# A change to a kernel

A Trainium2 kernel in Tile. Each change is traced through the code before it is run; then its result is given, and at the end why.

## The inputs

From the reference program:

~~~python
D_MODEL = 1024
BATCH = 1
SEQ = 1024
DEPTH = 1
DEC_BATCH = 8
DEC_SEQ = 1
PAST_LEN = 256
PAGE_SIZE = 128
N_HEADS = 16
HEAD_DIM = 64
KV_HEADS = 4
Q_PER_KV = N_HEADS // KV_HEADS
ATTN_SCALE = HEAD_DIM ** -0.5
IDX_HEADS = 8
IDX_DIM = 64
IDX_SCALE = IDX_DIM ** -0.5
IDX_W_SCALE = IDX_HEADS ** -0.5
TOPK_MAX = 256
QBLK = 128
D_SGU = D_MODEL
SGU_GROUPS = 8
SGU_CH = D_SGU // SGU_GROUPS
CHUNK = 128
D_FF = 4 * D_MODEL
PLE_DIM = 256
EPS = 1e-6
IN_SPLITS = (N_HEADS * HEAD_DIM, KV_HEADS * HEAD_DIM, KV_HEADS * HEAD_DIM,
             IDX_HEADS * IDX_DIM, IDX_DIM, IDX_HEADS, D_SGU, D_SGU, D_MODEL, D_MODEL)
IN_WIDTH = sum(IN_SPLITS)
kernel_name = "dsa_gmlp_gated_hybrid_step"
_first_inputs = setup_inputs
_narrow_inputs = setup_inputs
~~~

The reference program's inputs, by name, type and shape:

~~~text
x_prompt: float32 [1, 1024, 1024]
x_sample: float32 [8, 1, 1024]
cache_k: float32 [1, 20, 128, 4, 64]
cache_v: float32 [1, 20, 128, 4, 64]
cache_kidx: float32 [1, 20, 128, 64]
page_table: int32 [8, 2]
p_prompt: float32 [1, 1, 1024, 256]
p_sample: float32 [1, 8, 1, 256]
g_mix: float32 [1, 1024]
w_in: float32 [1, 1024, 6216]
g_q: float32 [1, 64]
g_k: float32 [1, 64]
g_sgu: float32 [1, 1024]
w_s: float32 [1, 8, 128, 128]
b_s: float32 [1, 8, 128]
w_o: float32 [1, 1024, 1024]
g_ffn: float32 [1, 1024]
w_up: float32 [1, 1024, 4096]
w_down: float32 [1, 4096, 1024]
g_ple: float32 [1, 1024]
w_pg: float32 [1, 1024, 1024]
w_p: float32 [1, 256, 1024]
~~~

## The kernel

This version passes the check below. Parts that the changes do not touch are left out, as marked.

~~~python
from contextlib import ExitStack
import concourse.bass as bass
import concourse.tile as tile
from concourse import mybir
from concourse._compat import with_exitstack
from concourse.masks import make_identity
F32 = mybir.dt.float32
F32R = mybir.dt.float32r
I32 = mybir.dt.int32
AF = mybir.ActivationFunctionType
ALU = mybir.AluOpType
PSUM = bass.MemoryType.PSUM
DRAM = bass.MemoryType.DRAM
P = 128
D = 1024
S = 1024
NB = 8
T = S + NB
G = T // 3
KC = D // P
NT = S // P
HQ = 16
HKV = 4
HD = 64
HI = 8
PAST = 256
NPG = 2
LD = PAST + 1
TOPK = 256
TOPK_D = 64
FFB = 8
EPS = 1e-6
NSLOT = 37
BUDGET = {"q": 3000.0, "k": 3000.0, "v": 3000.0, "ga": 3000.0, "vb": 3000.0, "u": 3000.0}
TAKEN = -3.2e38
FUTURE = -3.0e38
BETWEEN = -3.1e38
HIDE = -1e30
GROUPS = [(0, G), (G, 2 * G), (2 * G, 3 * G)]
LATE = [(TOPK, TOPK + (T - TOPK) // 2), (TOPK + (T - TOPK) // 2, T)]
@with_exitstack
def step_kernel(ctx, tc, xT, pT, w_in, w_o, w_up, w_down, w_pg, w_p, gv, gqk, wsT, b_s,
                cache_k, cache_v, cache_ki, pages, yT, kT, kiT, v_nat, vn_nat, vnsT):
    nc = tc.nc
    pe, act, dve, pool, sp = nc.tensor, nc.scalar, nc.vector, nc.gpsimd, nc.sync
    cst = ctx.enter_context(tc.tile_pool(name="cst", bufs=1))
    big = ctx.enter_context(tc.tile_pool(name="slots", bufs=1))
    sml = ctx.enter_context(tc.tile_pool(name="small", bufs=1))
    ps = ctx.enter_context(tc.tile_pool(name="ps", bufs=1, space=PSUM))
    drm = ctx.enter_context(tc.tile_pool(name="drm", bufs=1, space=DRAM))
    ctx.enter_context(tc.manual_schedule())
    def slot(name, shape=(P, T), dt=F32):
        return big.tile(list(shape), dt, name=name, tag="s", bufs=NSLOT)
    def part(name):
        return big.tile([P, G], F32, name=name, tag="part", bufs=3)
    def wide(name, dt=F32):
        return big.tile([P, KC, T], dt, name=name, tag="wide", bufs=1)
    def small(name, shape, dt=F32, bufs=1):
        return sml.tile(list(shape), dt, name=name, tag=name, bufs=bufs)
    def bank(name):
        return ps.tile([P, 512], F32, name=name, tag="mm", bufs=4)
    def bank2(name):
        return ps.tile([P, 1024], F32, name=name, tag="big", bufs=2)
# ... lines 64 to 66 left out
    debt = [0.0]
    def later(n, fn):
        deferred.append([n, fn])
    def pump(ns):
        debt[0] += ns
        while debt[0] > 0 and background:
            try:
                ns = next(background[0])
# ... lines 75 to 84 left out
    def drip():
        if tiny:
            tiny.pop(0)()
    def tick(ns=0.0):
        for gen in list(paced):
            if next(gen, None) is None:
                paced.remove(gen)
        due = []
        for d in deferred:
            d[0] -= 1
            if d[0] <= 0:
                due.append(d)
        for d in due:
            deferred.remove(d)
            d[1]()
        while tiny:
            drip()
        pump(ns)
    def flush():
        while deferred or tiny:
            while tiny:
                drip()
            tick()
# ... lines 108 to 115 left out
    at = [0]
    def load_weight(n):
        if n < len(plan) and n not in raws:
            src, k, _ = plan[n]
            raws[n] = slot("wraw", [P, k, P])
            sp.dma_start(out=raws[n], in_=src)
    def split_weight(n):
        if n < len(plan) and n not in halves:
            load_weight(n)
            _, k, eng = plan[n]
            hi = slot("whi", [P, k, P], F32R)
            lo = slot("wlo", [P, k, P], F32R)
            act.copy(hi, raws[n])
            eng.tensor_tensor(out=lo, in0=raws[n], in1=hi.bitcast(F32), op=ALU.subtract)
            halves[n] = (hi, lo)
    def weight():
        n = at[0]
        at[0] += 1
        split_weight(n)
        if n + 1 != w_in.shape[0]:
            split_weight(n + 1)
        if not n + 1 <= w_in.shape[0] <= n + 2:
            load_weight(n + 2)
        if n + 1 < len(plan) and plan[n + 1][1] < KC:
            split_weight(n + 2)
            load_weight(n + 3)
        return halves.pop(n)
    def dense(A, groups=GROUPS, W=None, base=0):
        hi, lo = W or weight()
        n = len(A[0])
        for a, b in groups:
            p = bank("acc")
            for k in range(n):
                for w, x in ((hi, A[0]), (hi, A[1]), (lo, A[0])):
                    mm(p[:, :b - a], w[:, base + k, :], x[k][:, a:b],
                       start=(k == 0 and w is hi and x is A[0]), stop=(k == n - 1 and w is lo))
            yield a, b, p[:, :b - a]
    def dense_in_step(A, jobs, hook=None):
        n = len(A[0])
        for k in range(n):
            for (hi, lo), groups, outs in jobs:
                for w, x in ((hi, A[0]), (hi, A[1]), (lo, A[0])):
                    for (a, b), p in zip(groups, outs):
                        mm(p[:, :b - a], w[:, k, :], x[k][:, a:b],
                           start=(k == 0 and w is hi and x is A[0]), stop=(k == n - 1 and w is lo))
            if hook:
                hook(k)
        return [[(a, b, p[:, :b - a]) for (a, b), p in zip(groups, outs)] for _, groups, outs in jobs]
    def split_scaled(src, hi, lo, g):
        act.activation(hi, src, AF.Copy, scale=g)
        dve.scalar_tensor_tensor(out=lo, in0=src, scalar=g, in1=hi.bitcast(F32),
                                 op0=ALU.mult, op1=ALU.subtract)
    def inv_rms(sq, n, name, then):
        p = bank2("nst")
        act.activation(p[:, NT:NT + 1], ident[:, 0:1], AF.Copy, scale=0.0)
        def sum_tile(t):
            m = P if t < NT else NB
            mm(p[:m, t:t + 1], sq[:, t * P:t * P + m], ones, start=True, stop=True)
        def power():
            r = small(name, [P, NT + 1])
            dve.tensor_scalar(r, p[:, :NT + 1], 1.0 / n, EPS, op0=ALU.mult, op1=ALU.add)
            pool.tensor_tensor(out=r, in0=r, in1=half[:, :NT + 1], op=ALU.pow)
            then(r, p)
        for t in range(NT + 1):
            tiny.append(lambda t=t: sum_tile(t))
        tiny.append(power)
    def along_tokens(r, q, name):
        R = slot(name)
        p = bank2("rb")
        for t in range(NT):
            pe.transpose(p[:, t * P:(t + 1) * P], r[:, t:t + 1].to_broadcast([P, P]), ident)
        pe.transpose(q[:, 512:512 + NB], r[:NB, NT:NT + 1].to_broadcast([NB, P]), ident[:NB, :NB])
        act.copy(R[:, :S], p)
        act.copy(R[:, S:], q[:, 512:512 + NB])
        return R
    def across(out, col):
        n = col.shape[0]
        mm(out, col.to_broadcast([n, 64]), ident[:n, :n], start=True, stop=True)
# ... lines 194 to 196 left out
    gvt = cst.tile([P, 4, KC], F32, name="gvt")
# ... lines 198 to 203 left out
    gqkt = cst.tile([P, 2], F32, name="gqkt")
    sp.dma_start(out=gqkt, in_=gqk)
    ident = cst.tile([P, P], F32, name="ident")
    make_identity(nc, ident)
    ones = cst.tile([P, 1], F32, name="ones")
    pool.memset(ones, 1.0)
    half = cst.tile([P, 18], F32, name="half")
    pool.memset(half, -0.5)
    pair = cst.tile([P, 2], F32, name="pair")
# ... lines 213 to 234 left out
    X = (xh, xl)
    gq8 = cst.tile([P, 1], F32, name="gq8")
# ... lines 237 to 245 left out
    def index_queries(c, a, b, p):
        q0, q1 = qis[2 * c], qis[2 * c + 1]
        act.copy(q0[0:64, a:b], p[0:64])
        act.copy(q1[64:128, a:b], p[64:128])
        dve.tensor_tensor(out=q0[64:128, a:b], in0=p[0:64], in1=q0[0:64, a:b].bitcast(F32), op=ALU.subtract)
        dve.tensor_tensor(out=q1[0:64, a:b], in0=p[64:128], in1=q1[64:128, a:b].bitcast(F32), op=ALU.subtract)
        if b == T:
            dve.tensor_copy(dqi[:, c, :], p[:, b - a - NB:])
    def input_norm():
        inv_rms(accsq, D, "r_x", lambda r, p: (norm.update(r=r, p=p), later(1, input_norm_along)))
    def input_norm_along():
        norm["R"] = along_tokens(norm["r"], norm["p"], "R_x")
        norm["r2"], norm["r2w"] = small("r2", [P, NT + 1]), small("r2w", [P, NT + 1])
        dve.tensor_tensor(out=norm["r2"], in0=norm["r"], in1=norm["r"], op=ALU.mult)
        dve.tensor_scalar(norm["r2w"], norm["r2"], HI ** -0.5 * HD ** -0.5, None, op0=ALU.mult)
        later(1, index_keys)
        later(2, index_weights)
    def index_keys():
        dve.tensor_tensor(out=kis[0:64, :], in0=kraw[0:64, :], in1=norm["R"][0:64, :], op=ALU.mult)
        sp.dma_start(out=kiT, in_=kis[0:64, :])
        pool.tensor_copy(kid, kis[0:64, S:])
        kih, kil = slot("kih", dt=F32R), slot("kil", dt=F32R)
        key_split.extend([kih, kil])
        act.copy(kih[0:64, :], kis[0:64, :])
        act.copy(kih[64:128, :], kis[0:64, :])
        dve.tensor_tensor(out=kil[0:64, :], in0=kis[0:64, :], in1=kih[0:64, :].bitcast(F32), op=ALU.subtract)
        act.copy(kil[64:128, :], kil[0:64, :].bitcast(F32))
    def index_weights():
        r2w = norm["r2w"]
        p = bank2("wit")
        for t in range(NT):
            pe.transpose(p[:, t * 64:(t + 1) * 64], kraw[64:128, t * P:(t + 1) * P], ident[64:128, 64:128])
        pe.transpose(p[:NB, 512:576], kraw[64:128, S:T], ident[64:128, 64:128])
        dve.tensor_tensor(out=wi[:, :NT, :], in0=p[:, :512].rearrange("p (t c) -> p t c", c=64)[:, :, :HI],
                          in1=r2w[:, :NT].unsqueeze(2).to_broadcast([P, NT, HI]), op=ALU.mult)
        dve.tensor_tensor(out=wi[:NB, NT, :], in0=p[:NB, 512:512 + HI],
                          in1=r2w[:NB, NT:].to_broadcast([NB, HI]), op=ALU.mult)
    at[0] = 2
# ... lines 284 to 288 left out
    for a, b, p in both[1]:
        index_queries(0, a, b, p)
    later(1, input_norm)
    for c in range(1, HI // 2):
        for a, b, p in dense(X, LATE):
# ... lines 294 to 300 left out
    def mask_tile(i):
        L = (i + 1) * P
        if i not in (2, 4):
            return slot("mask", [P, L])
        if not packs:
            packs[0] = slot("mask", [P, 1024])
        return packs[0][:, :L] if i == 2 else packs[0][:, 1024 - L:]
    def score_tiles(tiles):
        behind = None
        n = 0
        for i in tiles:
            L = (i + 1) * P
            mask[i] = m = mask_tile(i)
            for h in range(HI):
# ... lines 315 to 323 left out
                def behind(m=m, rl=rl, h=h, i=i, L=L):
                    if h == 0:
                        dve.tensor_scalar(m, rl, wi[:, i, h:h + 1], None, op0=ALU.mult)
                    else:
                        dve.scalar_tensor_tensor(out=m, in0=rl, scalar=wi[:, i, h:h + 1], in1=m,
                                                 op0=ALU.mult, op1=ALU.add)
                    debt[0] -= 1.1 * L + 60
                    if h == HI - 1:
                        pool.affine_select(out=m[:, L - P:], in_=m[:, L - P:], pattern=[[-1, P]],
                                           compare_op=ALU.is_ge, fill=FUTURE, base=0, channel_multiplier=1)
                        scored.add(i)
                n += 1
                if i > 3 or n % 2 == 0:
                    yield 1
        behind()
        yield 1
    scored = set()
    def take_round(m, rows=P):
        m8 = small("m8", [P, 8], bufs=4)
        dve.max(out=m8[:rows], in_=m)
        return lambda: dve.match_replace(out=m, in_to_replace=m8[:rows], in_values=m, imm_value=TAKEN)
    steps_done = {}
    def left(tiles):
        return TOPK // 4 + 2 - steps_done.get(tiles, 0)
    def take_tiles(tiles):
        while not all(i in scored for i in tiles):
            yield None
        for _ in range(TOPK // 8):
            ns = sum(1.06 * (i + 1) * P + 70 for i in tiles)
            later_ = [take_round(mask[i]) for i in tiles]
            yield ns
            for f in later_:
                f()
            steps_done[tiles] = steps_done.get(tiles, 0) + 2
            yield ns
        for i in tiles:
            dve.tensor_scalar(mask[i], mask[i], BETWEEN, HIDE, op0=ALU.is_gt, op1=ALU.mult)
            done.add(i)
        yield 1500.0
    paced.append(score_tiles(range(2, NT)))
    pairs = [(a, a + 1) for a in range(2, NT, 2)]
    takers = {t: take_tiles(t) for t in pairs}
    background.extend(takers.values())
    msgu_d = drm.tile([P, NT, T], F32, name="msgu_d")
    sga_d = drm.tile([P, NT, T], F32, name="sga_d")
    q_d = drm.tile([P, KC, T], F32, name="q_d")
    ks_d = drm.tile([HKV // 2, P, S], F32, name="ks_d")
    def head_scale(sq, f, then=None):
        env = {}
        def clear():
            env["p"] = bank2("hst")
            act.activation(env["p"][:, 2 * NT:2 * NT + 2], ident[:, 0:2], AF.Copy, scale=0.0)
        def sums():
            for t in range(NT + 1):
                tiny.append(lambda t=t: sum_tile(t))
            tiny.append(factor)
        def sum_tile(t):
            m = P if t < NT else NB
            mm(env["p"][:m, 2 * t:2 * t + 2], sq[:, t * P:t * P + m], pair, start=True, stop=True)
        def factor():
            p = env["p"]
            rb = r2.unsqueeze(2).to_broadcast([P, NT + 1, 2])
            dve.tensor_tensor(out=f, in0=p[:, :2 * NT + 2].rearrange("p (t h) -> p t h", h=2), in1=rb, op=ALU.mult)
            dve.tensor_scalar(f, f, 1.0 / HD, EPS, op0=ALU.mult, op1=ALU.add)
            pool.tensor_tensor(out=f, in0=f, in1=half.rearrange("p (t h) -> p t h", h=2), op=ALU.pow)
        def scale():
            dve.tensor_tensor(out=f, in0=f, in1=r.unsqueeze(2).to_broadcast([P, NT + 1, 2]), op=ALU.mult)
            if then:
                then()
        later(1, clear)
        later(2, sums)
        later(4, scale)
    s_q = small("s_q", [P, HQ // 2, NT + 1, 2])
    dq = small("dq", [P, KC, NB])
    for c in range(KC):
        qc, sq = slot("qc"), slot("sq")
        for a, b, p in dense(X):
            act.copy(qc[:, a:b], p)
            act.activation(sq[:, a:b], p, AF.Square)
            tick(BUDGET["q"])
        sp.dma_start(out=q_d[:, c, :], in_=qc)
        pool.tensor_copy(dq[:, c, :], qc[:, S:])
        head_scale(sq, s_q[:, c])
    dks = [None, None]
    def key_block(c, kr, sq):
        f = small("fk", [P, NT + 1, 2], bufs=2)
        def spread():
            fx = slot("fx", [P, NT, 2, 64])
            dve.tensor_copy(fx, f[:, :NT].unsqueeze(3).to_broadcast([P, NT, 2, 64]))
            def finish():
                pb, pd = bank2("kb"), bank2("kbd")
                for t in range(NT):
                    pe.transpose(pb[:, t * P:(t + 1) * P], fx[:, t].rearrange("p a b -> p (a b)"), ident)
                for h in range(2):
                    across(pd[h * 64:(h + 1) * 64, :NB], f[:NB, NT, h:h + 1])
                ko = slot("ko")
                dve.scalar_tensor_tensor(out=ko[:, :S], in0=kr[:, :S], scalar=gqkt[:, 1:2], in1=pb,
                                         op0=ALU.mult, op1=ALU.mult)
                dve.scalar_tensor_tensor(out=ko[:, S:], in0=kr[:, S:], scalar=gqkt[:, 1:2], in1=pd[:, :NB],
                                         op0=ALU.mult, op1=ALU.mult)
                sp.dma_start(out=kT[c], in_=ko)
                ks = slot("ks")
                act.activation(ks, ko, AF.Copy, scale=gq8)
                dks[c] = small("dks", [P, NB], bufs=2)
                pool.tensor_copy(dks[c], ks[:, S:])
                sp.dma_start(out=ks_d[c], in_=ks[:, :S])
            later(1, finish)
        head_scale(sq, f, spread)
    for c in range(HKV // 2):
        kr, sq = slot("kr"), slot("sq")
        for a, b, p in dense(X):
            act.copy(kr[:, a:b], p)
            act.activation(sq[:, a:b], p, AF.Square)
            tick(BUDGET["k"])
        key_block(c, kr, sq)
    vts = []
    vdec = small("vdec", [NB, HKV * HD])
    def value_block(c, vr):
        p = bank2("vtr")
        for n in range(NT):
            pe.transpose(p[:, n * P:(n + 1) * P], vr[:, n * P:(n + 1) * P], ident)
        vt = slot("vt", [P, NT, P])
        vts.append(vt)
        dve.tensor_tensor(out=vt, in0=p.rearrange("p (n c) -> p n c", c=P),
                          in1=r[:, :NT].unsqueeze(2).to_broadcast([P, NT, P]), op=ALU.mult)
        sp.dma_start(out=v_nat[:S, c * P:(c + 1) * P].rearrange("(n p) c -> p n c", p=P), in_=vt)
        p = bank2("vtd")
        pe.transpose(p[:NB, :P], vr[:, S:], ident)
        dve.tensor_tensor(out=vdec[:, c * P:(c + 1) * P], in0=p[:NB, :P],
                          in1=r[:NB, NT:].to_broadcast([NB, P]), op=ALU.mult)
        if c:
            sp.dma_start(out=v_nat[S:], in_=vdec)
    def project_values():
        for c in range(HKV // 2):
            vr = slot("vr")
            for a, b, p in dense(X):
                act.copy(vr[:, a:b], p)
                tick(BUDGET["v"])
            later(1, lambda c=c, vr=vr: value_block(c, vr))
    od = small("od", [P, KC, NB])
    def decode():
        pt = small("pt", [P, NB * NPG], I32)
        sp.dma_start(out=pt, in_=bass.AP(tensor=pages.tensor, offset=pages.offset, ap=[[0, P], [1, NB * NPG]]))
        io = small("io", [P, 1], I32)
        pool.iota(io, pattern=[[0, 1]], base=0, channel_multiplier=1)
        pf = small("pf", [P, NB * NPG + 1])
        idx = small("idx", [P, NB * NPG], I32)
        def page(out, cache, j):
            pool.indirect_dma_start(out=out, out_offset=None, in_=cache,
                                    in_offset=bass.IndirectOffsetOnAxis(ap=idx[:, j:j + 1], axis=0))
        sel = small("sel", [64, NB, HQ])
        pool.memset(sel, 1.0)
        pool.affine_select(out=sel, in_=sel, pattern=[[-HI, NB], [0, HQ]], compare_op=ALU.is_ge, fill=0.0,
                           base=0, channel_multiplier=1)
        pool.affine_select(out=sel, in_=sel, pattern=[[HI, NB], [0, HQ]], compare_op=ALU.is_ge, fill=0.0,
                           base=HI - 1, channel_multiplier=-1)
        own = small("own", [P, NB])
        pool.memset(own, 1.0)
        pool.affine_select(out=own, in_=own, pattern=[[-HQ, NB]], compare_op=ALU.is_ge, fill=0.0,
                           base=0, channel_multiplier=1)
        pool.affine_select(out=own, in_=own, pattern=[[HQ, NB]], compare_op=ALU.is_ge, fill=0.0,
                           base=HQ - 1, channel_multiplier=-1)
        wd = drm.tile([NB, HI], F32, name="wd")
        sp.dma_start(out=wd, in_=wi[:NB, NT, :])
        wc = small("wc", [NB * HI, 1])
        sp.dma_start(out=wc, in_=wd.rearrange("b (h o) -> (b h) o", o=1))
        yield 1
        yield 1
        dve.tensor_copy(pf[:, :NB * NPG], pt)
        dve.tensor_copy(pf[:, NB * NPG:], io)
        dve.tensor_scalar(idx, pf[:, :NB * NPG], float(P), pf[:, NB * NPG:], op0=ALU.mult, op1=ALU.add)
        kib = slot("kib", [P, NB * NPG, HD])
        zqi = slot("zqi", [64, NB, NB, HI])
        pool.memset(zqi, 0.0)
        for j in range(NB * NPG):
            page(kib[:, j, :], cache_ki, j)
            if j % 2 == 1:
                for h in range(2):
                    b = j // 2
                    pool.tensor_copy(zqi[:, b, b, h::2], dqi[h * 64:(h + 1) * 64, :, b])
                yield 1
        yield 1
        while len(paced) > 1 or deferred:
            yield 1
        p = bank2("dix")
        lg = p[:, :512]
        kbs = {}
        kb2 = slot("kb", [P, 2, 2, LD])
        dw = slot("dw", [P, 4, LD])
        for b in range(NB + 1):
            if b:
                mm(lg[:NB * HI, :LD], zqi[:, b - 1].rearrange("p a c -> p (a c)"), kbs.pop(b - 1),
                   start=(b == 1), stop=(b == NB))
            if b < NB:
                kp = p[:, 512:]
                for g in range(NPG):
                    pe.transpose(kp[:HD, g * P:(g + 1) * P], kib[:, b * NPG + g, :], ident)
                kbs[b] = kb = kb2[:HD, b % 2, 0, :]
                act.copy(kb[:, :PAST], kp[:HD, :PAST])
                act.copy(kb[:, PAST:], kid[:, b:b + 1])
            yield 1
        lr = dw[:NB * HI, 3, :]
        act.activation(lr, lg[:NB * HI, :LD], AF.Relu)
        pool.tensor_scalar(lr, lr, wc, None, op0=ALU.mult)
        yield 1
        mm(p[:, 512:512 + LD], sel.rearrange("p a c -> p (a c)"), lr, start=True, stop=True)
        dm = dw[:, 0, :]
        act.copy(dm, p[:, 512:512 + LD])
        yield 1
        for n in range(TOPK_D // 8):
            take_round(dm)()
            debt[0] -= 800.0
            if n % 4 == 3:
                yield 1
        pool.tensor_scalar(dm, dm, BETWEEN, HIDE, op0=ALU.is_gt, op1=ALU.mult)
        fp = bank2("dqs")
        for h in range(HQ):
            across(fp[(h % 2) * 64:(h % 2) * 64 + 64, (h // 2) * NB:(h // 2 + 1) * NB],
                   s_q[:NB, h // 2, NT, h % 2:h % 2 + 1])
        dve.tensor_tensor(out=dq, in0=dq, in1=fp[:, :KC * NB].rearrange("p (c b) -> p c b", b=NB), op=ALU.mult)
        zqs = [slot("zq", [P, NB, NB * HQ]) for _ in range(2)]
        for z in zqs:
            pool.memset(z, 0.0)
            yield 1
        for kv in range(HKV):
            if kv % 2:
                yield 1
            for h in range(2):
                o = (kv % 2) * 64
                base = zqs[kv // 2][o:o + 64, 0, 4 * kv + h:4 * kv + h + 1]
                dst = bass.AP(tensor=base.tensor, offset=base.offset,
                              ap=[base.ap[0], [2, 2], [NB * HQ + HQ, NB]])
                pool.tensor_copy(dst, dq[h * 64:(h + 1) * 64, 2 * kv:2 * kv + 2, :])
        pgs = {}
        def gather(b, cache):
            pgs[b] = t = slot("pg", [P, 4, HKV * HD])
            for j in range(4):
                page(t[:, j, :], cache, b * NPG + j)
        gather(0, cache_k)
        yield 1
        yield 1
        yield 1
        p = bank2("dsc")
        sd, kp = p[:, :512], p[:, 512:]
        for b in range(NB + 1):
            if b:
                kb = kbs.pop(b - 1)
                for c in range(2):
                    mm(sd[:, :LD], zqs[c][:, b - 1, :], kb[:, c, :], start=(b == 1 and c == 0),
                       stop=(b == NB and c == 1))
            if b < NB:
                if b % 2 == 1 and b + 1 < NB:
                    gather(b + 1, cache_k)
                for g in range(NPG):
                    t = pgs[b - b % 2][:, (b % 2) * 2 + g, :]
                    for c in range(2):
                        pe.transpose(kp[:, c * PAST + g * P:c * PAST + (g + 1) * P], t[:, c * P:(c + 1) * P], ident)
                kbs[b] = kb = kb2[:, b % 2]
                act.activation(kb[:, :, :PAST], kp.rearrange("p (c k) -> p c k", c=2), AF.Copy, scale=gq8)
                for c in range(2):
                    act.copy(kb[:, c, PAST:], dks[c][:, b:b + 1])
            yield 1
        pr = dw[:, 1, :]
        mx = small("dmx", [P, 3])
        dve.tensor_tensor_reduce(out=pr, in0=sd[:, :LD], in1=dm, scale=1.0, scalar=FUTURE, op0=ALU.add,
                                 op1=ALU.max, accum_out=mx[:, 0:1])
        dve.tensor_scalar(mx[:, 1:2], mx[:, 0:1], -1.0, None, op0=ALU.mult)
        act.activation(pr, pr, AF.Exp, bias=mx[:, 1:2], scale=1.0, accum_out=mx[:, 2:3])
        gather(0, cache_v)
        yield 1
        dve.reciprocal(mx[:, 2:3], mx[:, 2:3])
        dve.tensor_scalar(pr, pr, mx[:, 2:3], None, op0=ALU.mult)
        pn = small("pn", [P, NB])
        dve.tensor_scalar(pn, own, pr[:, PAST:], None, op0=ALU.mult)
        yield 1
        yield 1
        p = bank2("dpv")
        po, pp = p[:, :512], p[:, 512:]
        for g in range(NPG):
            pe.transpose(pp[:, g * P:(g + 1) * P], pr[:, g * P:(g + 1) * P], ident)
        pe.transpose(pp[:NB, 2 * P:3 * P], pn, ident)
        ptd = dw[:, 2, :PAST].rearrange("p (g r) -> p g r", g=NPG)
        act.copy(ptd, pp[:, :NPG * P].rearrange("p (g r) -> p g r", g=NPG))
        pnt = small("pnt", [NB, P])
        act.copy(pnt, pp[:NB, 2 * P:3 * P])
        yield 1
        yield 1
        for c in range(2):
            mm(po[:, c * P:(c + 1) * P], vdec[:, c * P:(c + 1) * P], pnt, start=(c == 0), stop=False,
               skip_group_check=True)
        for b in range(NB):
            if b % 2 == 1 and b + 1 < NB:
                gather(b + 1, cache_v)
            for g in range(NPG):
                t = pgs[b - b % 2][:, (b % 2) * 2 + g, :]
                for c in range(2):
                    mm(po[:, c * P + b * HQ:c * P + (b + 1) * HQ], t[:, c * P:(c + 1) * P],
                       ptd[:, g, b * HQ:(b + 1) * HQ], start=False, stop=(g == NPG - 1), skip_group_check=True)
            if b % 2:
                yield 1
        for kv in range(HKV):
            for h in range(2):
                o = (kv % 2) * 64
                base = po[o:o + 64, (kv // 2) * P + 4 * kv + h:(kv // 2) * P + 4 * kv + h + 1]
                src = bass.AP(tensor=base.tensor, offset=base.offset, ap=[base.ap[0], [2, 2], [HQ, NB]])
                dve.tensor_copy(od[h * 64:(h + 1) * 64, 2 * kv:2 * kv + 2, :], src)
    paced.append(decode())
    project_values()
    for g in range(NT):
        sg = slot("sg")
        for a, b, p in dense(X):
            dve.tensor_tensor(out=sg[:, a:b], in0=p, in1=R[:, a:b], op=ALU.mult)
            act.activation(sg[:, a:b], sg[:, a:b], AF.Tanh, scale=0.5)
            tick(BUDGET["ga"])
        pool.tensor_scalar(sg, sg, 0.5, 0.5, op0=ALU.mult, op1=ALU.add)
        sp.dma_start(out=sga_d[:, g, :], in_=sg)
    vacc = slot("vacc")
    vba = wide("vb")
    for g in range(NT):
        vb = vba[:, g, :]
        sq = vacc if g == 0 else slot("sq")
        for a, b, p in dense(X):
            dve.tensor_tensor(out=vb[:, a:b], in0=p, in1=R[:, a:b], op=ALU.mult)
            act.activation(vb[:, a:b], vb[:, a:b], AF.Gelu_apprx_tanh)
            act.activation(sq[:, a:b], vb[:, a:b], AF.Square)
            act.activation(vb[:, a:b], vb[:, a:b], AF.Copy, scale=gvt[:, 1, g:g + 1])
            tick(BUDGET["vb"])
        if g:
            pool.tensor_tensor(out=vacc, in0=vacc, in1=sq, op=ALU.add)
    wst = slot("wst", [P, NT, P])
    sp.dma_start(out=wst, in_=wsT)
    pool.affine_select(out=wst, in_=wst, pattern=[[0, NT], [1, P]], compare_op=ALU.is_ge, fill=0.0,
                       base=0, channel_multiplier=-1)
    bh = slot("bh", [P, NT, P])
    sp.dma_start(out=bh, in_=bass.AP(tensor=b_s.tensor, offset=b_s.offset, ap=[[0, P], [1, NT * P]]))
    pool.tensor_scalar(bh, bh, 0.5, None, op0=ALU.mult)
    w00 = small("w00", [P, NT])
    sp.dma_start(out=w00, in_=bass.AP(tensor=wsT.tensor, offset=wsT.offset, ap=[[0, P], [P, NT]]))
    pool.tensor_scalar(w00, w00, 0.5, None, op0=ALU.mult)
    vnd = small("vnd", [P, NT, NB])
    rvd = small("rvd", [P, NB])
    rv = [None]
    def value_norm():
        inv_rms(vacc, D, "r_v", lambda r, p: (rv.__setitem__(0, r), later(1, lambda: more(p))))
        def more(pd):
            pe.transpose(pd[:, 512:512 + NB], rv[0][:NB, NT:].to_broadcast([NB, P]), ident[:NB, :NB])
            act.copy(rvd, pd[:, 512:512 + NB])
            mix_in(0)
    mixed = {}
    def mix_in(g):
        vg = vba[:, g, :]
        p = bank2("vt")
        for n in range(NT):
            pe.transpose(p[:, n * P:(n + 1) * P], vg[:, n * P:(n + 1) * P], ident)
        vn = slot("vn", [P, NT, P])
        dve.tensor_tensor(out=vn, in0=p.rearrange("p (n c) -> p n c", c=P),
                          in1=rv[0][:, :NT].unsqueeze(2).to_broadcast([P, NT, P]), op=ALU.mult)
        sp.dma_start(out=vn_nat[:, g * P:(g + 1) * P].rearrange("(n p) c -> p n c", p=P), in_=vn)
        dve.tensor_tensor(out=vnd[:, g, :], in0=vg[:, S:], in1=rvd, op=ALU.mult)
        later(2 if g else 1, lambda: mix_out(g, vn))
    def mix_out(g, vn):
        p = bank2("mix")
        for n in range(NT):
            mm(p[:, n * P:(n + 1) * P], vn[:, n, :], wst[:, g, :], start=True, stop=True)
        mixed[g] = mx = slot("mx")
        dve.scalar_tensor_tensor(out=mx[:, :S].rearrange("p (n t) -> p n t", t=P),
                                 in0=p.rearrange("p (n t) -> p n t", t=P), scalar=0.5,
                                 in1=bh[:, g, :].unsqueeze(1).to_broadcast([P, NT, P]),
                                 op0=ALU.mult, op1=ALU.add)
        dve.tensor_scalar(mx[:, S:], vnd[:, g, :], w00[:, g:g + 1], bh[:, g, 0:1], op0=ALU.mult, op1=ALU.add)
    khd, kld = {}, {}
    kss = {}
    def load_keys(c2):
        kss[c2] = slot("ks", [P, S])
        sp.dma_start(out=kss[c2], in_=ks_d[c2])
    def split_keys(c):
        o, x = (c % 2) * 64, 64 - (c % 2) * 64
        ks = kss[c // 2]
        kh, kl = slot("kh", [P, S], F32R), slot("kl", [P, S], F32R)
        act.copy(kh[o:o + 64, :S], ks[o:o + 64, :S])
        act.copy(kh[x:x + 64, :S], ks[o:o + 64, :S])
        dve.tensor_tensor(out=kl[o:o + 64, :S], in0=ks[o:o + 64, :S],
                          in1=kh[o:o + 64, :S].bitcast(F32), op=ALU.subtract)
        act.copy(kl[x:x + 64, :S], kl[o:o + 64, :S].bitcast(F32))
        khd[c], kld[c] = kh, kl
    qts, qsts = {}, {}
    def load_queries(i):
        qts[i] = slot("qt", [P, KC, P])
        sp.dma_start(out=qts[i], in_=q_d[:, :, i * P:(i + 1) * P])
        qsts[i] = [None, None]
    def stack_hi(i, h):
        o = h * 64
        qsts[i][h] = t = slot("qst", [P, KC, P], F32R)
        act.copy(t[o:o + 64], qts[i][o:o + 64])
    def stack_lo(i, h):
        o, x = h * 64, 64 - h * 64
        t = qsts[i][h]
        dve.tensor_tensor(out=t[x:x + 64], in0=qts[i][o:o + 64], in1=t[o:o + 64].bitcast(F32), op=ALU.subtract)
    def stack_first():
        for h in range(2):
            stack_hi(order[0], h)
            stack_lo(order[0], h)
    order = [7, 1, 6, 2, 5, 3, 4, 0]
    us = {}
    def sgu_u(g):
        us[g] = u = slot("u")
        for a, b, p in dense(X):
            dve.tensor_tensor(out=u[:, a:b], in0=p, in1=R[:, a:b], op=ALU.mult)
            act.activation(u[:, a:b], u[:, a:b], AF.Gelu_apprx_tanh)
            tick(BUDGET["u"])
    def sgu_gate(g):
        u, mx = us.pop(g), mixed.pop(g)
        for a, b, p in dense(X):
            sg = part("sg")
            dve.tensor_tensor(out=sg, in0=p, in1=R[:, a:b], op=ALU.mult)
            act.activation(sg, sg, AF.Tanh, scale=0.5)
            dve.scalar_tensor_tensor(out=mx[:, a:b], in0=sg, scalar=1.0, in1=mx[:, a:b],
                                     op0=ALU.add, op1=ALU.mult)
            tick(BUDGET["u"])
        pool.tensor_tensor(out=u, in0=u, in1=mx, op=ALU.mult)
        sp.dma_start(out=msgu_d[:, g, :], in_=u)
    later(2, value_norm)
    sgu_u(0)
    for g in range(NT):
        if g + 1 < NT:
            sgu_u(g + 1)
            later(1, lambda g=g: mix_in(g + 1))
        else:
            load_keys(0)
            load_queries(order[0])
            later(1, lambda: split_keys(0))
            later(2, stack_first)
            later(3, lambda: load_keys(1))
        sgu_gate(g)
    while paced:
        tick()
    sp.dma_start(out=vnsT, in_=vnd)
    flush()
    m = wide("m")
    m01 = slot("m01", [P, 2 * P])
    pool.memset(m01, 0.0)
    pool.affine_select(out=m01[:, P:], in_=m01[:, P:], pattern=[[-1, P]], compare_op=ALU.is_ge, fill=HIDE,
                       base=0, channel_multiplier=1)
    mask[1], mask[0] = m01, m01[:, P:]
    engines = {"PE": pe, "ACT": act, "DVE": dve, "Pool": pool, "SP": sp}
    ops = []
    class Op:
        def __init__(self, eng, ns, fn, deps=(), prio=0.0, lag=0.0):
            self.eng = (eng,) if isinstance(eng, str) else eng
            self.ns = ns if isinstance(ns, tuple) else (ns,)
            self.fn, self.prio, self.lag = fn, prio, lag
            self.deps = [d for d in deps if d is not None]
            self.end = None
            self.on = None
            ops.append(self)
        def start(self, n, free):
            t = free[self.eng[n]]
            for d in self.deps:
                t = max(t, d.end + d.lag + (180.0 if d.on != self.eng[n] else 0.0))
            return t
    def emit():
        free = dict.fromkeys(engines, 0.0)
        todo = list(ops)
        while todo:
            best = None
            for o in todo:
                if any(d.end is None for d in o.deps):
                    continue
                t, e, n = min((o.start(n, free), o.start(n, free) + o.ns[n], n) for n in range(len(o.eng)))
                if len(o.eng) > 1:
                    e, t, n = min((o.start(n, free) + o.ns[n], o.start(n, free), n) for n in range(len(o.eng)))
                key = (t, o.prio)
                if best is None or key < best[0]:
                    best = (key, o, t, e, n)
            _, o, t, e, n = best
            o.end, o.on = e, o.eng[n]
            free[o.on] = e
            o.fn(engines[o.on])
            todo.remove(o)
        return max(free.values())
    keys_ready = {0: None}
    for c in range(1, HKV):
        def ready(_, c=c):
            if c // 2 not in kss:
                load_keys(c // 2)
            split_keys(c)
        keys_ready[c] = Op("ACT", 2800.0, ready, [keys_ready[c - 1]], prio=2 * c - 3.5)
    taken = {}
    prev = None
    for tiles in pairs:
        rounds = [i for i in tiles if i not in done]
        if rounds:
            gen = takers[tiles]
            for _ in range(left(tiles)):
                prev = Op("DVE", sum(1.06 * (i + 1) * P + 70 for i in tiles),
                          lambda e, gen=gen: next(gen, None), [prev], prio=50.0)
            for i in tiles:
                taken[i] = prev
    units = [(order[n + h], c) for n in range(0, NT, 2) for c in range(HKV) for h in range(2)]
    q_ops = {order[0]: []}
    s_ops, s_used, t_ops, t_used, pv_ops, ends, lasts = [], [], [], [], [], [], []
    q_last = {}
    def query_ops(i, deps, prio):
        env = {}
        ld = Op("SP", 60.0, lambda e: load_queries(i), deps, prio, lag=3000.0)
        out = []
        for h in range(2):
            a = Op("ACT", 950.0, lambda e, h=h: stack_hi(i, h), [ld], prio)
            out.append(Op("DVE", 1150.0, lambda e, h=h: stack_lo(i, h), [a], prio))
        q_ops[i] = out
    def unit_ops(n, i, c):
        L = (i + 1) * P
        cols = slice(i * P, (i + 1) * P)
        env = {"p": [], "pt": {}}
        per = 4 if L <= 256 else 2 if L <= 512 else 1
        prio = float(n)
        back2 = ends[n - 2] if n >= 2 else None
        back3 = ends[n - 3] if n >= 3 else None
        room = lasts[n - 3] if n >= 3 else None
        def load(eng):
            env["ga"], env["ms"] = small("ga", [P, 2, P], bufs=3), small("ms", [P, 2, P], bufs=3)
            eng.dma_start(out=env["ga"], in_=sga_d[:, 2 * c:2 * c + 2, cols])
            eng.dma_start(out=env["ms"], in_=msgu_d[:, 2 * c:2 * c + 2, cols])
            env["mx"], env["sum"] = small("mx4", [P, 8], bufs=4), small("sm4", [P, 4], bufs=4)
        ld = Op("SP", 120.0, load, [back3], prio, lag=3000.0)
        def scores(eng, h):
            p = env["sc", h] = bank2("sc")
            lhs = qsts[i][h % 2][:, 2 * c + h // 2, :]
            for a in range(0, L, 512):
                b = min(L, a + 512)
                mm(p[:, a:b], lhs, khd[c][:, a:b], start=True, stop=False)
                mm(p[:, a:b], lhs, kld[c][:, a:b], start=False, stop=True)
        def masked(eng, h):
            if h % per == 0:
                env["room"] = slot("p", [P, per, L])
            s = env["room"][:, h % per, :]
            env["p"].append(s)
            eng.tensor_tensor_reduce(out=s, in0=env["sc", h][:, :L], in1=mask[i], scale=1.0, scalar=FUTURE,
                                     op0=ALU.add, op1=ALU.max, accum_out=env["mx"][:, h:h + 1])
        def bias(eng, h):
            sc = s_q[:, 2 * c + h // 2, i, h % 2:h % 2 + 1]
            eng.scalar_tensor_tensor(out=env["mx"][:, 4 + h:5 + h], in0=env["mx"][:, h:h + 1], scalar=-1.0, in1=sc,
                                     op0=ALU.mult, op1=ALU.mult)
        def exponential(eng, h):
            s = env["p"][h]
            sc = s_q[:, 2 * c + h // 2, i, h % 2:h % 2 + 1]
            eng.activation(s, s, AF.Exp, bias=env["mx"][:, 4 + h:5 + h], scale=sc, accum_out=env["sum"][:, h:h + 1])
        exps = []
        for h in range(4):
            deps = q_ops[i] + [keys_ready[c], room, s_ops[-1] if s_ops else None,
                               s_used[-2] if len(s_used) >= 2 else None]
            so = Op("PE", 0.85 * L + 20, lambda e, h=h: scores(e, h), deps, prio)
            s_ops.append(so)
            mo = Op("DVE", 1.06 * L + 80, lambda e, h=h: masked(e, h), [so, ld, taken.get(i)], prio)
            s_used.append(mo)
            bo = Op("DVE", 130.0, lambda e, h=h: bias(e, h), [mo], prio)
            exps.append(Op("ACT", 1.06 * L + 150, lambda e, h=h: exponential(e, h), [bo], prio))
        def inverse(eng):
            rc = small("rc4", [P, 4], bufs=2)
            eng.reciprocal(rc, env["sum"])
            env["rx"] = small("rx", [P, 4, 64], bufs=1)
            eng.tensor_copy(env["rx"], rc.unsqueeze(2).to_broadcast([P, 4, 64]))
        iv = Op("DVE", 500.0, inverse, exps + [back2], prio + 0.2)
        def along(eng):
            env["po"] = bank("po")
            for a in range(2):
                eng.transpose(env["po"][:, 256 + a * P:256 + (a + 1) * P],
                              env["rx"][:, 2 * a:2 * a + 2].rearrange("p a b -> p (a b)"), ident)
        def gated(eng):
            env["g2"] = small("g2", [P, 2, P], bufs=2)
            eng.tensor_tensor(out=env["g2"], in0=env["po"][:, 256:].rearrange("p (a t) -> p a t", a=2),
                              in1=env["ga"], op=ALU.mult)
        al = Op("PE", 220.0, along, [iv, back2], prio + 0.2)
        gt = Op("DVE", 340.0, gated, [al], prio + 0.2)
        def turn(eng, j):
            env["pp", j] = pp = bank("pp")
            for h in range(4):
                eng.transpose(pp[:, h * P:(h + 1) * P], env["p"][h][:, j * P:(j + 1) * P], ident)
        def keep(eng, j):
            env["pt", j] = pt = big.tile([P, 2, 2, P], F32, name="pt", tag="pt", bufs=3)
            src = env["pp", j].rearrange("p (a b t) -> p a b t", a=2, b=2)
            if eng is act:
                eng.copy(pt, src)
            else:
                eng.tensor_copy(pt, src)
        def values(eng, j):
            pt = env["pt", j]
            for h in range(2):
                mm(env["po"][h * 64:(h + 1) * 64, :256], vts[c // 2][:, j, (c % 2) * HD:(c % 2 + 1) * HD],
                   pt[:, :, h, :], start=(j == 0), stop=(j == i))
        for j in range(i + 1):
            to = Op("PE", 430.0, lambda e, j=j: turn(e, j),
                    exps + [t_ops[-1] if t_ops else None, t_used[-2] if len(t_used) >= 2 else None], prio + 0.1)
            t_ops.append(to)
            ko = Op(("ACT", "DVE"), (500.0, 620.0), lambda e, j=j: keep(e, j),
                    [to, pv_ops[-3] if len(pv_ops) >= 3 else None], prio - 0.5)
            t_used.append(ko)
            pv_ops.append(Op("PE", 460.0, lambda e, j=j: values(e, j),
                             [ko, gt, pv_ops[-1] if pv_ops else None], prio))
        lasts.append(t_ops[-1])
        def merge(eng):
            eng.tensor_tensor(out=env["g2"], in0=env["po"][:, :256].rearrange("p (a t) -> p a t", a=2),
                              in1=env["g2"], op=ALU.mult)
        def add(eng):
            eng.tensor_tensor(out=m[:, 2 * c:2 * c + 2, cols], in0=env["g2"], in1=env["ms"], op=ALU.add)
        mg = Op("DVE", 340.0, merge, [pv_ops[-1]], prio - 0.5)
        ends.append(Op("Pool", 700.0, add, [mg], prio))
    for n, (i, c) in enumerate(units):
        if i not in q_ops:
            query_ops(i, [lasts[n - 4]] if n >= 4 else [], n - 8.0)
        unit_ops(n, i, c)
    emit()
    ga, ms = small("gad", [P, KC, NB]), small("msd", [P, KC, NB])
    sp.dma_start(out=ga, in_=sga_d[:, :, S:])
    sp.dma_start(out=ms, in_=msgu_d[:, :, S:])
    pool.tensor_tensor(out=od, in0=od, in1=ga, op=ALU.mult)
    pool.tensor_tensor(out=m[:, :, S:], in0=od, in1=ms, op=ALU.add)
    W0 = weight()
    mh, ml = [], []
    for k in range(KC):
        h, l = slot("mh", dt=F32R), slot("ml", dt=F32R)
        act.copy(h, m[:, k, :])
# ... lines 946 to 952 left out
    def in_step(A, hook=None, W=None):
        return dense_in_step(A, [(W or weight(), GROUPS, [bank("acc") for _ in GROUPS])], hook)[0]
    class Norm:
        def __init__(self, gi, name):
            self.gi, self.name = gi, name
            self.hi, self.lo = [None] * KC, [None] * KC
            self.acc = slot("acc")
        def square(self, k):
            if k == 0:
                act.activation(self.acc, x1[k], AF.Square)
            else:
                sq = slot("sq")
                act.activation(sq, x1[k], AF.Square)
                eng = dve if k == KC - 1 else pool
                eng.tensor_tensor(out=self.acc, in0=self.acc, in1=sq, op=ALU.add)
        def split(self, k):
            self.hi[k], self.lo[k] = slot("nh", dt=F32R), slot("nl", dt=F32R)
            split_scaled(x1[k], self.hi[k], self.lo[k], gvt[:, self.gi, k:k + 1])
        def keep(self, r, q):
            self.r, self.q = r, q
        def hook(self, k):
            if k == 3:
                inv_rms(self.acc, D, "r_" + self.name, self.keep)
            while tiny:
                drip()
            if k == 6:
                self.R = along_tokens(self.r, self.q, "R_" + self.name)
    M = (mh, ml)
# ... lines 981 to 993 left out
    for f in range(FFB):
# ... lines 995 to 1016 left out
        for o in range(4):
            W = weight()
# ... lines 1019 to 1042 left out
def kernel(x_prompt, x_sample, cache_k, cache_v, cache_kidx, page_table, p_prompt, p_sample, g_mix, w_in,
# ... lines 1044 to 1047 left out
    def lay(a):
        return np.ascontiguousarray(np.asarray(a))
    def chunks(w):
        k, m = w.shape
        return lay(w.reshape(k // P, P, m // P, P).transpose(2, 1, 0, 3))
    def feature_major(a, b):
        a = np.concatenate([np.asarray(a).reshape(S, -1), np.asarray(b).reshape(NB, -1)], 0)
        return lay(a.T.reshape(-1, P, T))
# ... lines 1056 to 1065 left out
    ins = {
# ... lines 1067 to 1075 left out
        "gqk": lay(np.stack([np.tile(np.asarray(g)[0], 2) for g in (g_q, g_k)], 1)),
        "wsT": lay(np.asarray(w_s)[0].transpose(2, 0, 1)),
        "b_s": lay(np.asarray(b_s)[0]),
        "cache_k": lay(np.asarray(cache_k)[0].reshape(-1, HKV * HD)),
        "cache_v": lay(np.asarray(cache_v)[0].reshape(-1, HKV * HD)),
        "cache_ki": lay(np.asarray(cache_kidx)[0].reshape(-1, HD)),
        "pages": lay(np.asarray(page_table).reshape(1, -1)),
# ... lines 1083 to 1088 left out
    args = {n: nc.dram_tensor(n, a.shape, mybir.dt.from_np(a.dtype), kind="ExternalInput").ap()
            for n, a in ins.items()}
    args.update({n: nc.dram_tensor(n, s, F32, kind="ExternalOutput").ap() for n, s in outs.items()})
# ... lines 1092 to 1094 left out
    def token_major(a):
        return np.asarray(a).reshape(-1, T).T
# ... lines 1097 to 1106 left out
~~~

## The check

Each version is built for the chip and then run in the instruction-level simulator with its race detector on. The run must end, and the outputs must be finite and agree with the reference within bounds. A version can fail by a data race, a semaphore race, a deadlock, NaN or inf, wrong values, a read of memory that it has not written, or a refusal by the build. The simulator fills memory that was never written with NaN and refuses most reads of bytes that still belong to an earlier tile. Tile gives a tile its slot at its first write; tiles of one tag take their slots in the order in which the code first writes them, while other ready work may be reordered; a deadlock over slots is found when the kernel is built.

## Change 1, to the kernel above

~~~diff
--- before.py
+++ after.py
@@ -559,9 +559,9 @@
             pgs[b] = t = slot("pg", [P, 4, HKV * HD])
             for j in range(4):
                 page(t[:, j, :], cache, b * NPG + j)
-        gather(0, cache_k)
-        yield 1
-        yield 1
+        for n in range(2):
+            gather(2 * n, cache_k)
+            yield 1
         yield 1
         p = bank2("dsc")
         sd, kp = p[:, :512], p[:, 512:]
@@ -572,8 +572,8 @@
                     mm(sd[:, :LD], zqs[c][:, b - 1, :], kb[:, c, :], start=(b == 1 and c == 0),
                        stop=(b == NB and c == 1))
             if b < NB:
-                if b % 2 == 1 and b + 1 < NB:
-                    gather(b + 1, cache_k)
+                if b % 2 == 1 and b + 3 < NB:
+                    gather(b + 3, cache_k)
                 for g in range(NPG):
                     t = pgs[b - b % 2][:, (b % 2) * 2 + g, :]
                     for c in range(2):
@@ -589,8 +589,9 @@
                                  op1=ALU.max, accum_out=mx[:, 0:1])
         dve.tensor_scalar(mx[:, 1:2], mx[:, 0:1], -1.0, None, op0=ALU.mult)
         act.activation(pr, pr, AF.Exp, bias=mx[:, 1:2], scale=1.0, accum_out=mx[:, 2:3])
-        gather(0, cache_v)
-        yield 1
+        for n in range(2):
+            gather(2 * n, cache_v)
+            yield 1
         dve.reciprocal(mx[:, 2:3], mx[:, 2:3])
         dve.tensor_scalar(pr, pr, mx[:, 2:3], None, op0=ALU.mult)
         pn = small("pn", [P, NB])
@@ -612,8 +613,8 @@
             mm(po[:, c * P:(c + 1) * P], vdec[:, c * P:(c + 1) * P], pnt, start=(c == 0), stop=False,
                skip_group_check=True)
         for b in range(NB):
-            if b % 2 == 1 and b + 1 < NB:
-                gather(b + 1, cache_v)
+            if b % 2 == 1 and b + 3 < NB:
+                gather(b + 3, cache_v)
             for g in range(NPG):
                 t = pgs[b - b % 2][:, (b % 2) * 2 + g, :]
                 for c in range(2):
@@ -740,9 +741,11 @@
             dve.scalar_tensor_tensor(out=mx[:, a:b], in0=sg, scalar=1.0, in1=mx[:, a:b],
                                      op0=ALU.add, op1=ALU.mult)
             tick(BUDGET["u"])
+        later(2, lambda: gate_out(g, u, mx))
+    def gate_out(g, u, mx):
         pool.tensor_tensor(out=u, in0=u, in1=mx, op=ALU.mult)
         sp.dma_start(out=msgu_d[:, g, :], in_=u)
-    later(2, value_norm)
+    later(3, value_norm)
     sgu_u(0)
     for g in range(NT):
         if g + 1 < NT:
~~~

### Trace

1. The diff, in order.
 - K gathers: `gather(0, cache_k)` and two bare yields become gathers of 0 and 2 with a yield after each; the third yield stays. Touches `pgs`, tag "s" (37 slots), Pool's queue.
 - K loop: `gather(b + 1)` if `b + 1 < NB` becomes `gather(b + 3)` if `b + 3 < NB`.
 - V start: gathers of 0 and 2, one yield more than before.
 - V loop: the same index change.
 - `sgu_gate`: the product and the store to `msgu_d` move into `gate_out`, run two ticks later.
 - `value_norm` is deferred by 3 ticks instead of 2.

2. Is every page pair gathered before its read? K: `pgs[0]` and `pgs[2]` come before the loop. At b=1 `gather(4)`, at b=3 `gather(6)`, at b=5 the test is 8 < 8, false. Reads use `pgs[b - b % 2]`: 0,0,2,2,4,4,6,6. Each key is written at least two steps before its first read. The last index used is 6*2+3 = 15 of 16 columns of `idx`. V has the same indices: 0 and 2 before, 4 at b=1, 6 at b=3.

3. Can a V gather replace a K tile still needed? `gather(0, cache_v)` rebinds `pgs[0]` only after the K loop has written its b=7 transposes. The tile is a fresh `slot("pg", ...)`, so old bytes are guarded by the slot's release. Within the V loop the `t` for b=0 and 1 is fetched from `pgs[0]` while only keys 4 and 6 are added. Names are right.

4. Ticks, needed for the slot count. Score_tiles yields 4+4+32+1 = 41 times on the printed lines (lines 315 to 323 are left out). Tick 1 is the first of q; q ends at 24, k at 30, v at 36, ga at 60, vb at 84. Decode starts at tick 31, reaches its wait at 42, and there `paced` is down to one and `deferred` is empty (the last value_block ran at 37). The index loop takes 42 to 50, the rest up to 58; `gather(0)` falls at 59, `gather(2)` at 60, the K loop at 62 to 70. So `gather(4)` is at tick 63 and `gather(6)` at 65.

5. Does a third live `pg` exceed 37 slots? At tick 65 (vb g=1, second group) the tiles with later uses are: X 16 (xh and xl, whose creation is left out; no other tag has room), R 1, masks 5 (packs, 3, 5, 6, 7), vts 2, weights 2+2+1 raw, vacc and sq 2, kb, dw and two zq 4. That is 35. With pg 2 and 4 it is 37, and pg 6 is a 38th. In the old code only pg 2 and 4 were alive there. So `gather(6)` may find no free slot and must wait for one.

6. Does that wait close into a cycle? It stands on Pool. The nearest release is pg 2, whose last readers are the b=3 transposes on PE, written just after `gather(6)`. They read pg 2, filled by earlier gathers, and write `kp`, which needs the ACT copies of b=2. Those copies write `kb2[:, 0]`, needing the b=0 products, and `dks`, long since made. Nothing in that chain needs pg 6 or any Pool instruction behind `gather(6)`, and no other first write on tag "s" lies between. PE can therefore run the transposes while Pool waits, after which the slot is free. Since ready work on other engines may go ahead of the stalled first write, this is a wait and not a cycle. A builder that placed instructions strictly in written order would stop here; the stated slot rule does not say that.

7. Other slot peaks. Tick 63: g=0 has no separate sq and its weight pair is already used, so 35 even with three pg. Tick 67: pg 4 and 6 only, 37. V phase (71 to 81): kb and both zq are dead, so three pg fit. Decode ends at 81, with the extra yield, before `sgu_u(0)` begins at 85.

8. `gate_out` capture: `g`, `u`, `mx` are locals of one call of `sgu_gate`, so the lambda cannot see a later trip's values. `gate_out` is defined at the outer level before the first call. All three groups' products into `mx` are issued before it is queued. `later(2)` queued after gate g's third tick fires at the second tick of the next `sgu_u`.

9. Slots there: X 16, R 1, masks 5, vts 2, weights 5, wst and bh 2 make 31. Old u and mx, next u and mx, and the newest u add 5, total 36. At g=7 only two weight tiles remain because `weight()` skips the split and load at the end of w_in, and wst and bh are done. With u6, mx6, u7, mx7, ks, qt, kh, kl and two qst the sum is 36. `gate_out(6)` comes earlier in `deferred` than `stack_first`, so it also runs first in that tick.

10. Is `msgu_d` written before the attention reads it? The last `gate_out(7)` is still in `deferred` after the loop. `while paced` does nothing, then `flush()` ticks until `deferred` is empty, before `emit()`. The loads of `ms` follow in written order, so the tracked DRAM tile orders them after the store.

11. `value_norm` at 3: it fires on the third tick of `sgu_u(0)` (87). The tiny queue drains in the same tick, `more` runs at 88 with `mix_in(0)`, and `mix_out(0)` at 89 sets `mixed[0]`. `sgu_gate(0)` pops it only after tick 90. Is PSUM short? Decode's "dpv" is done at 81; "nst" and "vt" are the two "big" banks at 88, and "mix" comes after `rvd` and the transposed vt have been read. Two suffice.

12. Engines: Pool's product in `gate_out` reads only SBUF, legal since GPSIMD has no PSUM access (the Trainium skill's PSUM page). Gathers stay on GpSimd, where the DMA page puts indirect DMA. No operand changes shape.

13. Weighing: indices, names and deferred order hold. The riskiest new access is the first write of pg 6, possibly a 38th tile in 37 slots; the b=3 transposes `t = pgs[b - b % 2]...` on PE release pg 2 without needing Pool. A pass is expected; a slot deadlock at build is the residual risk.

Verdict before the run: it passes the check (chance of passing: 70 in 100).

### Result

The version passed the check.

## Why change 1 passed

A near version deadlocked:

~~~text
DeadlockException: Deadlock detected!
Tile wlo_3617 (needed by I-3619, InstTensorTensor from kernel.py::129) is waiting for a slot of tag 's' of pool 'slots' (bufs=37); all of that tag's slots are held by R_x_402, dw_2712, kb_2711, mask_1374, mask_1778, mask_2206, mask_611, mask_779, pg_3409, pg_3455, pg_3513, pg_3561, vacc_3476, vt_2299, vt_2483, whi_3478, whi_3616, wlo_3479, wraw_3482, xh_115, xh_124, xh_131, xh_138, xh_145, xh_152, xh_159, xh_166, xl_116, xl_125, xl_132, xl_139, xl_146, xl_153, xl_160, xl_167, zq_3258, zq_3259.
If the tiles on a line above must be live at the same time, raise bufs= for their tag or give some of them another tag.
[cut]
~~~

From that version to this one:

~~~diff
--- before.py
+++ after.py
@@ -560,5 +560,5 @@
             for j in range(4):
                 page(t[:, j, :], cache, b * NPG + j)
-        for n in range(4):
+        for n in range(2):
             gather(2 * n, cache_k)
             yield 1
@@ -573,4 +573,6 @@
                        stop=(b == NB and c == 1))
             if b < NB:
+                if b % 2 == 1 and b + 3 < NB:
+                    gather(b + 3, cache_k)
                 for g in range(NPG):
                     t = pgs[b - b % 2][:, (b % 2) * 2 + g, :]
~~~

Tag "s" has 37 slots, so the danger is too many live `pg` tiles. The near version ran `for n in range(4)` with `gather(2 * n, cache_k)` before the K loop. Its message lists all 37 holders: 16 `xh`/`xl`, `R_x`, five masks, two `vt`, `dw`, `kb`, two `zq`, `vacc`, two `whi`, one `wlo`, one `wraw` and four `pg`. `wlo_3617`, the second half of the next weight, was the 38th. On the printed yields no K transpose had yet been written. Likely the ring closes through ACT: the Square into `sq` needs a later "s" slot, and the `kb` copies behind it hold back the transposes on PE.

This version starts with two pairs, and the K loop reaches b=1 before that split. `if b % 2 == 1 and b + 3 < NB:` adds the third pair there, and the reads of `pgs[0]` follow at once. When `wlo` is needed only pairs 2 and 4 are live: with them 35 tiles are held, `wlo` is the 36th, the next `wraw` replaces the one that the split has read, and `sq` is the 37th. At b=3 `gather(6)` is a 38th, but the b=3 transposes written next release pair 2 and need nothing behind that gather on Pool. The slot rule comes from the check's text, the holders from the message.

On a chip. No chip run of this version is shown, and a pass in the simulator leaves that open.

The trace in hindsight. The forecast was right, and steps 5 and 6 decided it: 35 tiles plus `pg` 2 and 4 make 37, `gather(6)` is a 38th, and the b=3 transposes free pair 2. The message's holders confirm the trace's X 16, five masks and two `vt`, which partly rested on left-out lines. Step 4's tick count used left-out `score_tiles` lines; the message's order, `vacc_3476` between `pg_3455` and `pg_3513`, fits it. Step 8 is false for the last trips: "fires at the second tick of the next `sgu_u`". After gate 6 no `sgu_u` follows, so that one fires in gate 7, as step 9 has it, and gate 7's product runs in `flush()`. The pass settles step 6's doubt about a builder that stops in written order.

To carry over. When a prefetch is deepened in a nearly full pool tag, count live tiles at each later first write, not only at the new gather. Then check that the reads freeing the oldest tile do not wait for the next first write on that tag, directly or through work behind it on an engine.
